# A change to a kernel

A Trainium2 kernel in Tile for eight cores. Each change is traced through the code before it is run; then its result is given, and at the end why.

## The inputs

From the reference program:

~~~python
D_MODEL = 1024
BATCH = 1
SEQ = 512
DEPTH = 1
GRID_W = 64
CTX_LEN = 256
D_CONV = 1024
CONV_WIDTH = 31
N_HEADS = 8
QK_NOPE = 128
QK_ROPE = 64
V_DIM = 128
Q_LORA = 384
KV_LORA = 256
ROPE_THETA = 10000.0
Q_BLOCK = 128
ATTN_SCALE = (QK_NOPE + QK_ROPE) ** -0.5
D_FF = ((8 * D_MODEL // 3 + 255) // 256) * 256
EPS = 1e-6
_OFF_Q = 2 * D_CONV
_OFF_KV = _OFF_Q + Q_LORA
_OFF_KR = _OFF_KV + KV_LORA
_OFF_GATE = _OFF_KR + QK_ROPE
D_IN = _OFF_GATE + 2 * D_MODEL
kernel_name = "hybrid_conformer_mla_dit_block"
_first_inputs = setup_float32
_narrow_inputs = setup_float32
~~~

The reference program's inputs, by name, type and shape, before any split over the cores:

~~~text
x: bfloat16 [1, 512, 1024]
c: bfloat16 [1, 1024]
ctx: bfloat16 [1, 256, 1024]
c_ctx: bfloat16 [1024]
w_mod: bfloat16 [1, 1024, 6144]
b_mod: bfloat16 [1, 6144]
g_mix: bfloat16 [1, 1024]
g_ffn: bfloat16 [1, 1024]
w_in: bfloat16 [1, 1024, 4800]
g_q: bfloat16 [1, 384]
g_kv: bfloat16 [1, 256]
w_uq: bfloat16 [1, 384, 1536]
w_ukv: bfloat16 [1, 256, 2048]
w_o_mla: bfloat16 [1, 1024, 1024]
w_dw: bfloat16 [1, 31, 1024]
b_dw: bfloat16 [1, 1024]
ln_g: bfloat16 [1, 1024]
ln_b: bfloat16 [1, 1024]
w_pw: bfloat16 [1, 1024, 1024]
w_out: bfloat16 [1, 1024, 1024]
w_13: bfloat16 [1, 1024, 5632]
w_2: bfloat16 [1, 2816, 1024]
g_final: bfloat16 [1024]
~~~

## The kernel

This version passes the check below.

~~~python
import numpy as np
import concourse.bass as bass
import concourse.tile as tile
from concourse import mybir
BF = mybir.dt.bfloat16
H = mybir.dt.float16
F32 = mybir.dt.float32
AF = mybir.ActivationFunctionType
OP = mybir.AluOpType
AX = mybir.AxisListType
G = [list(range(8))]
P = 128
EPS = 1e-6
SCALE = 192.0 ** -0.5
ALL = ("core_a", "core_b", "hbm")
def input_shard_spec():
    return {
        "x": (None, ("core_a", "core_b"), None), "ctx": (None, ("core_a", "core_b"), None),
        "b_dw": (None, ALL),
        "w_dw": (None, None, ALL), "w_uq": (None, None, ALL), "w_ukv": (None, None, ALL),
    }
def _tables():
    tok = np.arange(512)
    inv = 10000.0 ** (-np.arange(0, 32, 2, dtype=np.float64) / 32.0)
    ang = np.zeros((64, 512))
    sgn = np.zeros((64, 1))
    for i in range(64):
        pos = tok // 64 if i < 32 else tok % 64
        ang[i] = pos * inv[i % 16]
        sgn[i] = -1.0 if (i % 32) < 16 else 1.0
    cs = np.concatenate([np.cos(ang), np.sin(ang) * sgn], axis=0)
    perm = np.zeros((128, 128))
    for i in range(64):
        perm[i, i] = 1.0
        perm[i ^ 16, 64 + i] = 1.0
    dup = np.zeros((128, 128))
    for i in range(64):
        for a in (0, 64):
            for b in (0, 64):
                dup[a + i, b + i] = 1.0
    big = np.concatenate([np.eye(128), perm, dup, cs], axis=1).astype(np.float16)
    flags = np.zeros((8, 128, 4), np.float32)
    for r in range(8):
        m = 1.0 - r % 2
        flags[r, :, 0] = m
        flags[r, :, 1] = 1.0 - m
        flags[r, :, 2] = 1.0 / 384 if r % 2 == 0 else 1.0 / 256
    return big, flags.reshape(1024, 4)
def kernel(tc: tile.TileContext, ins: dict, outs: list) -> None:
    nc = tc.nc
    v, act, pe, gp, sp = nc.vector, nc.scalar, nc.tensor, nc.gpsimd, nc.sync
    from contextlib import ExitStack
    es = ExitStack()
    es.enter_context(nc.allow_non_contiguous_dma("strided weight slices"))
    es.enter_context(nc.allow_low_precision("16-bit activations"))
    big_np, flag_np = _tables()
    cdram = nc.inline_tensor(big_np, name="ctab")
    fdram = nc.inline_tensor(flag_np, name="ftab")
    pool = es.enter_context(tc.sbuf_pool(name="sb", bufs=1))
    share = {"wm01": "B", "h2E0": "B", "wag": "C", "h2E2": "C", "hxE": "A", "yE": "A",
             "wl": "E", "x1E": "E", "yn": "f0", "x2": "f0", "ye": "f1", "h2": "f1",
             "latEx": "L", "wm24": "L", "w2": "w2", "hE0": "kp", "hE1": "krr", "hE2": "kn", "hh0": "vv", "hh1": "xn", "hh2": "cn", "m1": "sg",
             "ot": "w_out", "accP": "m2", "accPb": "uc2", "tmp0": "f0", "tmp1": "f1", "tmp2": "xn", "tmp3": "cn", "riE": "ct", "h2E1": "xt", "h2s": "w_o_mla", "yE": "w_pw", "x1b": "diag"}
    def T(shape, dt, name):
        return pool.tile(shape, dt, name=name, tag=share.get(name, name))
    def xchg(dst, src, stream, pat="R p f -> S p R f", a2a=False):
        with tc.collective(replica_groups=G, shared_outs=[dst], sems=1, stream=stream) as cc:
            (recv,) = cc.sems
            kw = {"rearrange" if a2a else "repeat": pat}
            inc = cc.remote_dma_broadcast_einops(dst, src, remote_sem=recv, **kw)
            cc.wait_inc(recv, inc, acquire=[dst])
    class Group:
        def __init__(self, outs, stream):
            self.cm = tc.collective(replica_groups=G, shared_outs=outs, sems=len(outs), stream=stream)
            self.cc = self.cm.__enter__()
            self.sems = list(self.cc.sems)
        def send(self, dst, src, pat="R p f -> S p R f", a2a=False):
            kw = {"rearrange" if a2a else "repeat": pat}
            sem = self.sems.pop(0)
            inc = self.cc.remote_dma_broadcast_einops(dst, src, remote_sem=sem, **kw)
            self.cc.wait_inc(sem, inc, acquire=[dst])
        def close(self):
            self.cm.__exit__(None, None, None)
    A2A = "R p S f -> S p R f"
    row = lambda ap: ap.flatten().rearrange("(a b) -> a b", b=P)
    ms = tc.manual_schedule(engines={mybir.EngineType.PE, mybir.EngineType.Activation, mybir.EngineType.DVE, mybir.EngineType.SP, mybir.EngineType.Pool})
    es.enter_context(ms)
    I32 = mybir.dt.int32
    epst = T([P, 1], F32, "epst")
    c2 = T([P, 2, 8], BF, "c2")
    xt = T([P, 1024], BF, "xt")
    ct = T([64, 1024], BF, "ct")
    ctab = T([P, 896], H, "ctab")
    vecA = T([61, P], BF, "vecA")
    vecC = T([64, P], BF, "vecC")
    fl = T([P, 4], F32, "fl")
    ident, perm, dup, csq = ctab[:, 0:P], ctab[0:64, P:2 * P], ctab[:, 2 * P:3 * P], ctab[:, 384:896]
    sp.dma_start(out=xt[:], in_=ins["x"][0])
    act.dma_start(out=c2[:, 0, :], in_=ins["c"][0].rearrange("(p k) -> p k", p=P))
    act.dma_start(out=c2[:, 1, :], in_=ins["c_ctx"][:].rearrange("(p k) -> p k", p=P))
    act.dma_start(out=ct[:], in_=ins["ctx"][0])
    act.preload_act_table_set("natural_log_exp_and_others")
    pid = sp.partition_id()
    c_id = pid % 2
    wmv = ins["w_mod"][0].rearrange("(p k) c -> p k c", p=P)
    winv = ins["w_in"][0].rearrange("(k p) c -> p k c", p=P)
    wm01 = T([P, 8, 256], BF, "wm01")
    sp.dma_start(out=wm01[:], in_=wmv[:, :, bass.ds(pid * 256, 256)])
    sp.dma_start(out=vecA[0:48, :], in_=row(ins["b_mod"][:, :]))
    sp.dma_start(out=vecA[48:56, :], in_=row(ins["g_mix"][:, :]))
    sp.dma_start(out=vecA[56:59, :], in_=row(ins["g_q"][:, :]))
    sp.dma_start(out=vecA[59:61, :], in_=row(ins["g_kv"][:, :]))
    sp.dma_start(out=fl[:], in_=fdram[bass.ds(pid * P, P), :])
    wl = T([P, 8, 384], BF, "wl")
    for k in (0, 2):
        sp.dma_start(out=wl[:, k:k + 2], in_=winv[:, k:k + 2, bass.ds(2048 + c_id * 384, 384)])
    v.memset(epst[:], EPS)
    ones = T([P, P], BF, "ones")
    v.memset(ones[:], 1.0)
    ss = T([P, 2], F32, "ss")
    rs = T([P, 2], F32, "rs")
    v.memset(ss[:], 1.0)
    gt = T([P, 3], F32, "gt")
    v.memset(gt[:], 1.0)
    up = T([P, 542], BF, "up")
    gp.memset(up[:], 0.0)
    kp = T([P, 768], H, "kp")
    gp.memset(kp[64:128, 512:768], 0.0)
    pidv = v.partition_id()
    tv = pidv // 2
    cv = pidv % 2
    def rsqrt(dst, src, scale):
        act.activation(dst, src, AF.Ln, scale=scale, bias=epst[:])
        act.activation(dst, dst, AF.Exp, scale=-0.5)
    wz = T([P, 512], BF, "wz")
    v.memset(wz[:], 0.0)
    def warm(n, tag):
        w = pp.tile([P, 512], F32, name="wrm", tag=tag, bufs=1)
        for _ in range(n):
            pe.matmul(w[:], wz[:, 0:P], wz[:], start=True, stop=True)
    psA = tc.psum_pool(name="psA", bufs=1)
    pp = psA.__enter__()
    small = lambda shape, dt, name: pp.tile(shape, dt, name=name, tag="small", bufs=1)
    xn = T([P, 1024], H, "xn")
    cn = T([64, 1024], H, "cn")
    ce = T([P, 16], F32, "ce")
    c2f = c2[:].rearrange("p j k -> p (j k)")
    v.tensor_scalar(ce[:], c2f, -80.0, None, OP.max)
    act.activation(ce[:], ce[:], AF.Exp, scale=-1.0)
    act.dma_start(out=ctab[:], in_=cdram[:, :])
    v.scalar_tensor_tensor(xn[:], xt[:], 1.0, xt[:], OP.mult, OP.mult, accum_out=ss[:, 0:1])
    act.activation(rs[:, 0:1], ss[:, 0:1], AF.Ln, scale=1.0 / 1024, bias=epst[:])
    act.activation(rs[:, 0:1], rs[:, 0:1], AF.Exp, scale=-0.5)
    v.tensor_scalar(ce[:], ce[:], 1.0, None, OP.add)
    v.reciprocal(ce[:], ce[:])
    sc = T([P, 8, 2], BF, "sc")
    v.tensor_tensor(sc[:].rearrange("p k j -> p j k"), ce[:].rearrange("p (j k) -> p j k", j=2), c2[:], OP.mult)
    act.activation(cn[:], ct[:], AF.Square, accum_out=ss[0:64, 1:2])
    act.activation(rs[:, 1:2], ss[:, 1:2], AF.Ln, scale=1.0 / 1024, bias=epst[:])
    act.activation(rs[:, 1:2], rs[:, 1:2], AF.Exp, scale=-0.5)
    v.tensor_scalar(xn[:], xt[:], rs[:, 0:1], None, OP.mult)
    v.tensor_copy(wl[0:1, 4, 0:1], xn[0:1, 0:1])
    sp.dma_start(out=wl[:, 4:8], in_=winv[:, 4:8, bass.ds(2048 + c_id * 384, 384)])
    wag = T([P, 2, 8, P], BF, "wag")
    for i in (1, 0):
        sp.dma_start(out=wag[:, i], in_=winv[:, :, bass.ds(i * 1024 + pid * P, P)])
    warm(4, "lp0")
    mp = small([P, 4], F32, "mp")
    for h in range(2):
        for k in range(8):
            pe.matmul(mp[:, 2 * h:2 * h + 2], wm01[:, k, h * P:(h + 1) * P], sc[:, k, :], start=(k == 0), stop=(k == 7))
    md = T([P, 4], F32, "md")
    v.tensor_copy(md[:], mp[:])
    mdE = T([P, 8, 4], F32, "mdE")
    xchg(mdE[:], md[:], "m")
    v.tensor_scalar(cn[:], ct[:], rs[0:64, 1:2], None, OP.mult)
    sp.dma_start(out=vecC[0:31, :], in_=ins["w_dw"][0])
    sp.dma_start(out=vecC[31:32, :], in_=ins["b_dw"][:, :])
    for i, n in enumerate(["g_ffn", "ln_g", "ln_b"]):
        act.dma_start(out=vecC[32 + 8 * i:40 + 8 * i, :], in_=row(ins[n][:, :]))
    act.dma_start(out=vecC[56:64, :], in_=row(ins["g_final"][:]))
    idb = T([P, P], BF, "idb")
    v.tensor_copy(idb[:], ident)
    xTp = [pp.tile([P, 4, P], H, name=f"xTp{i}") for i in range(2)]
    cTp = [pp.tile([P, 5 - 2 * i, 64], H, name=f"cTp{i}") for i in range(2)]
    for k in range(8):
        pe.transpose(xTp[k // 4][:, k % 4, :], xn[:, k * P:(k + 1) * P], ident)
    vpA = small([P, 61], BF, "vpA")
    pe.transpose(vpA[:], vecA[:], idb[0:61, 0:61])
    vA = T([P, 61], F32, "vA")
    v.tensor_copy(vA[:], vpA[:])
    warm(2, "lp1")
    for k in range(8):
        pe.transpose(cTp[k // 5][:, k % 5, :], cn[:, k * P:(k + 1) * P], ctab[0:64, 0:64])
    warm(2, "lp2")
    b1 = T([P, 8], F32, "b1")
    v.tensor_scalar(b1[:], vA[:, 8:16], 1.0, None, OP.add)
    mdv = mdE[:].rearrange("p r (h j) -> p (r h) j", h=2)
    bc2 = lambda ap: ap.unsqueeze(2).broadcast_to([P, 8, 2])
    tA = T([P, 8, 2], F32, "tA")
    tB = T([P, 8, 2], F32, "tB")
    v.tensor_tensor(tA[:], mdv[:, 8:16, :], bc2(b1[:]), OP.add)
    v.tensor_tensor(tB[:], mdv[:, 0:8, :], bc2(vA[:, 0:8]), OP.add)
    v.tensor_tensor(tA[:], tA[:], bc2(vA[:, 48:56]), OP.mult)
    wuq = T([P, 3, 192], BF, "wuq")
    wukv = T([P, 2, 256], BF, "wukv")
    hx = T([P, 8, 192], H, "hx")
    hxo = T([P, 512], H, "hxo")
    hxE = T([P, 8, 512], H, "hxE")
    wg = T([P, 8, 256], BF, "wg")
    mod_v = lambda out, src, k, j: v.tensor_scalar(out, src, tA[:, k, j:j + 1], tB[:, k, j:j + 1], OP.mult, OP.add)
    mod_a = lambda out, src, k, j: act.activation(out, src, AF.Identity, scale=tA[:, k, j:j + 1], bias=tB[:, k, j:j + 1])
    gr = Group([hxE[:, :, 0:256], hxE[:, :, 256:512]], "h")
    def own_half(i):
        v.tensor_copy(hxo[:, 256 * i:256 * i + 256].rearrange("p (k f) -> p k f", k=4), hx[:, 4 * i:4 * i + 4, bass.ds(cv * 64, 64)])
        gr.send(hxE[:, :, 256 * i:256 * i + 256], hxo[:, 256 * i:256 * i + 256])
    for k in range(4):
        mod_v(hx[:, k, 0:128], xTp[0][:, k, :], k, 0)
        mod_a(hx[:, 4 + k, 0:128], xTp[1][:, k, :], 4 + k, 0)
    own_half(0)
    for k in range(5):
        mod_v(hx[:, k, 128:192], cTp[0][:, k, :], k, 1)
        if k < 3:
            mod_a(hx[:, 5 + k, 128:192], cTp[1][:, k, :], 5 + k, 1)
        if k == 1:
            own_half(1)
    gr.close()
    for w in (wuq[0:1, 0, 0:1], wukv[0:1, 0, 0:1], wg[0:1, 0, 0:1]):
        v.tensor_copy(w, hxo[0:1, 511:512])
    sp.dma_start(out=wukv[:], in_=ins["w_ukv"][0].rearrange("(k p) c -> p k c", p=P))
    sp.dma_start(out=wuq[:], in_=ins["w_uq"][0].rearrange("(k p) c -> p k c", p=P))
    sp.dma_start(out=wg[:, 0:4], in_=winv[:, 0:4, bass.ds(2752 + pid * 256, 256)])
    gs = T([P, 3], F32, "gs")
    v.tensor_copy(gt[:, 0:2], vA[:, 59:61])
    v.tensor_scalar(gt[:], gt[:], fl[:, 1:2], None, OP.mult)
    v.scalar_tensor_tensor(gs[:], vA[:, 56:59], fl[:, 0:1], gt[:], OP.mult, OP.add)
    hxv = hxE[:].rearrange("p r (k f) -> p k r f", k=8)
    lps = [pp.tile([P, 192], F32, name=f"lp{j}", tag=f"lp{j}") for j in range(3)]
    for k in (0, 1, 5, 2, 6, 3, 4, 7):
        for j in range(3):
            pe.matmul(lps[j][:], wl[:, k, j * P:(j + 1) * P], hx[:, k, :], start=(k == 0), stop=(k == 7))
    xrp = pp.tile([P, 8, P], BF, name="xrp", tag="cTp1")
    for k in range(8):
        pe.transpose(xrp[:, k, :], xt[:, k * P:(k + 1) * P], idb[:])
    lsq = T([P, 3, 192], BF, "lsq")
    act.activation(lsq[:, 0, :], lps[0][:], AF.Square)
    act.activation(lsq[:, 1, :], lps[1][:], AF.Square)
    act.activation(lsq[:, 2, :], lps[2][:], AF.Square, scale=fl[:, 0:1])
    lsp = small([P, 192], F32, "lsp")
    for j in range(3):
        pe.matmul(lsp[:], ones[:], lsq[:, j, :], start=(j == 0), stop=(j == 2))
    lr = T([P, 192], F32, "lr")
    lrh = T([P, 192], H, "lrh")
    lr2 = T([P, 192], H, "lr2")
    act.activation(lr[:], lsp[:], AF.Ln, scale=fl[:, 2:3], bias=epst[:])
    act.activation(lrh[:], lr[:], AF.Exp, scale=-0.5)
    lg = T([P, 3, 192], H, "lg")
    for j in range(3):
        v.tensor_scalar(lg[:, j, :], lps[j][:], gs[:, j:j + 1], None, OP.mult)
    latx = T([P, 3, 128], H, "latx")
    latc = T([P, 3, 64], H, "latc")
    latEx = T([P, 8, 384], H, "latEx")
    latEc = T([P, 8, 192], H, "latEc")
    v.tensor_scalar(lr2[:], lrh[:], fl[:, 0:1], fl[:, 1:2], OP.mult, OP.add)
    gr = Group([latEx[:], latEc[:]], "l")
    for dst, e, c0, c1 in ((latx, latEx, 0, 128), (latc, latEc, 128, 192)):
        v.tensor_tensor(dst[:, 0:2, :], lg[:, 0:2, c0:c1], lrh[:, c0:c1].unsqueeze(1).broadcast_to([P, 2, c1 - c0]), OP.mult)
        v.tensor_tensor(dst[:, 2, :], lg[:, 2, c0:c1], lr2[:, c0:c1], OP.mult)
        gr.send(e[:], dst[:].rearrange("p j f -> p (j f)"))
    gr.close()
    us = T([P, 8, 128], BF, "us")
    attE = T([P, 8, 64], BF, "attE")
    gE = T([P, 8, 128], H, "gE")
    md2E = T([P, 32], F32, "md2E")
    gr = Group([us[:, :, 0:64], md2E[:].rearrange("p (r f) -> p r f", r=8), attE[:], gE[:]], "c")
    lvx = latEx[:].rearrange("p (t g) (j f) -> p g j t f", g=2, j=3)
    lvc = latEc[:].rearrange("p (t g) (j f) -> p g j t f", g=2, j=3)
    act.preload_act_table_set("exp_and_others")
    wsq = {n: T([P, 8, 1024], BF, n) for n in ("w_o_mla", "w_pw", "w_out")}
    wm24 = T([P, 8, 512], BF, "wm24")
    w13 = T([P, 8, 2, 384], BF, "w13")
    w2 = T([P, 22, 512], BF, "w2")
    f0 = nc.s_assert_within(pid * 384 - ((pid + 1) // 8) * 256, 0, 2432)
    pieces = {"wg": (wg[0:1, 4, 0:1], wg[:, 4:8], winv[:, 4:8, bass.ds(2752 + pid * 256, 256)]),
              "m24a": (wm24[0:1, 0, 0:1], wm24[:, 0:4], wmv[:, 0:4, bass.ds(2048 + pid * 512, 512)]),
              "m24b": (wm24[0:1, 4, 0:1], wm24[:, 4:8], wmv[:, 4:8, bass.ds(2048 + pid * 512, 512)])}
    for a_, n in (("o", "w_o_mla"), ("p", "w_pw"), ("t", "w_out")):
        wv = ins[n][0].rearrange("(k p) c -> p k c", p=P)
        for i in range(4):
            pieces[f"{a_}{i}"] = (wsq[n][0:1, 2 * i, 0:1], wsq[n][:, 2 * i:2 * i + 2, :], wv[:, 2 * i:2 * i + 2, :])
    w13v = ins["w_13"][0].rearrange("(k p) (h c) -> p k h c", p=P, h=2)
    for i, (k0, k1) in enumerate(((0, 4), (4, 6), (6, 8))):
        for h in range(2):
            pieces[f"f{2 * i + h}"] = (w13[0:1, k0, h, 0:1], w13[:, k0:k1, h, :], w13v[:, k0:k1, h, bass.ds(f0, 384)])
    w2v = ins["w_2"][0].rearrange("(t p) c -> p t c", p=P)
    for m in range(3):
        for i, ts in enumerate((slice(m, m + 10, 3), slice(m + 12, m + 19, 3))):
            for h in range(2):
                pieces[f"d{4 * m + 2 * i + h}"] = (w2[0:1, ts.start, h * 256:h * 256 + 1], w2[:, ts, h * 256:h * 256 + 256],
                                                  w2v[:, ts, bass.ds(c_id * 256 + h * 512, 256)])
    for h in range(2):
        pieces[f"d{12 + h}"] = (w2[0:1, 21, h * 256:h * 256 + 1], w2[:, 21, h * 256:h * 256 + 256], w2v[:, 21, bass.ds(c_id * 256 + h * 512, 256)])
    g, dst, sr = pieces.pop("o1")
    for k in range(2):
        pieces[f"o1{'ab'[k]}"] = (wsq["w_o_mla"][0:1, 2 + k, 0:1], dst[:, k], sr[:, k])
    def load(src, names, gates=9):
        for i, n in enumerate(names.split()):
            g, dst, sr = pieces.pop(n)
            if i < gates:
                v.tensor_copy(g, src)
            sp.dma_start(out=dst, in_=sr)
    load(latc[0:1, 0, 0:1], "wg p0")
    xres = T([P, 8, 64], BF, "xres")
    v.tensor_copy(xres[:], xrp[:, :, bass.ds(cv * 64, 64)])
    gps = pp.tile([P, 512], F32, name="gps", tag="xTp0")
    aps = pp.tile([P, 512], F32, name="aps", tag="xTp1")
    sg = T([P, 512], F32, "sg")
    sgt = T([P, 8, 2, 64], H, "sgt")
    for w, p in ((wag[:, 1], gps), (wag[:, 0], aps)):
        for k in range(8):
            pe.matmul(p[:], w[:, k, :], hxv[:, k], start=(k == 0), stop=(k == 7))
        if p is gps:
            vpC = small([P, 64], BF, "vpC")
            pe.transpose(vpC[:], vecC[:], idb[0:64, 0:64])
            act.activation(sg[:], gps[:], AF.Tanh, scale=0.5)
    vC = T([P, 64], F32, "vC")
    v.tensor_copy(vC[:], vpC[:])
    hw = T([P, 31], F32, "hw")
    v.tensor_scalar(hw[:], vC[:, 0:31], 0.5, None, OP.mult)
    lnh = T([P, 16], F32, "lnh")
    v.tensor_scalar(lnh[:], vC[:, 40:56], 0.5, None, OP.mult)
    wur = T([P, 3, 128], BF, "wur")
    v.tensor_copy(wur[:, :, 0:64], wuq[:, :, 128:192])
    for s in range(2):
        for h in range(2):
            d0, s0 = 64 + s * 32 + h * 16, 128 + s * 32 + (1 - h) * 16
            v.tensor_copy(wur[:, :, d0:d0 + 16], wuq[:, :, s0:s0 + 16])
    diag = T([P, 31, P], BF, "diag")
    TA, TD = range(19, 27), range(27, 31)
    for j in range(19):
        if j % 3 == 2:
            act.activation(diag[:, j, :], idb[:], AF.Copy, scale=hw[:, j:j + 1])
        else:
            (gp if j % 3 == 0 and j < 12 else v).tensor_scalar(diag[:, j, :], idb[:], hw[:, j:j + 1], None, OP.mult)
    v.scalar_tensor_tensor(up[:, 15:527], sg[:], 1.0, aps[:], OP.add, OP.mult)
    psA.__exit__(None, None, None)
    psB = tc.psum_pool(name="psB", bufs=1, reuse_waits="tile")
    pp = psB.__enter__()
    PS = lambda: pp.tile([P, 512], F32, name="ps", tag="ps", bufs=2)
    PSS = lambda: pp.tile([P, 1024], F32, name="S", tag="S", bufs=2)
    accP = T([P, 512], F32, "accP")
    accPb = T([P, 512], BF, "accPb")
    tmps = [T([P, 512], F32, f"tmp{i}") for i in range(4)]
    def prod(i):
        j = TA[i]
        act.activation((accP if i == 0 else tmps[i % 4])[:], up[:, j:j + 512], AF.Copy, scale=hw[:, j:j + 1])
        if i:
            gp.tensor_tensor((accPb if i == 7 else accP)[:], accP[:], tmps[i % 4][:], OP.add)
    for i in range(3):
        prod(i)
    cps = []
    def conv(j0, j1):
        for j in range(j0, j1):
            pe.matmul(cps[0][:], diag[:, j, :], up[:, j:j + 512], start=(j == 0), stop=False)
    qn = T([P, 512], H, "qn")
    qr = T([P, 512], H, "qr")
    kn = T([P, 768], H, "kn")
    krr = T([P, 768], H, "krr")
    vv = T([P, 6, P], H, "vv")
    ckv = T([P, 2, 256], H, "ckv")
    p0 = PS()
    pe.matmul(p0[:], perm, lvx[0:64, 1, 2, :, :], start=True, stop=True)
    v.tensor_tensor(kp[:, 0:512], p0[:], csq, OP.mult)
    load(kp[0:1, 0:1], "p1")
    p3 = PS()
    for j in range(3):
        pe.matmul(p3[:], wur[:, j, :], lvx[:, 0, j, :, :], start=(j == 0), stop=(j == 2))
    v.scalar_tensor_tensor(qr[:], p3[:], SCALE, csq, OP.mult, OP.mult)
    v.tensor_copy(kp[0:64, 512:768].rearrange("p (t f) -> p t f", t=4), lvc[0:64, 1, 2, :, :])
    p1 = PSS()
    for j in range(2):
        pe.matmul(p1[:, 0:512], wukv[:, j, 0:128], lvx[:, 1, j, :, :], start=(j == 0), stop=(j == 1))
    for j in range(2):
        pe.matmul(p1[:, 512:768], wukv[:, j, 0:128], lvc[:, 1, j, :, :], start=(j == 0), stop=(j == 1))
    act.activation(kn[:], p1[:, 0:768], AF.Copy)
    prod(3)
    p5 = PSS()
    pe.matmul(p5[:, 0:512], dup, kp[:, 0:512], start=True, stop=True)
    pe.matmul(p5[:, 512:768], dup, kp[:, 512:768], start=True, stop=True)
    p2 = PS()
    for j in range(3):
        pe.matmul(p2[:], wuq[:, j, 0:128], lvx[:, 0, j, :, :], start=(j == 0), stop=(j == 2))
    act.activation(qn[:], p2[:], AF.Copy, scale=SCALE)
    v.tensor_copy(krr[:, 0:512], p5[:, 0:512])
    v.tensor_copy(krr[:, 512:768], p5[:, 512:768])
    v.tensor_copy(ckv[:].rearrange("p j (t f) -> p j t f", t=4), lvc[:, 1, 0:2, :, :])
    load(qr[0:1, 0:1], "p2 p3")
    cps.append(pp.tile([P, 512], F32, name="cp", tag="cp"))
    p6 = PSS()
    for t in range(6):
        for j in range(2):
            lhs = lvx[:, 1, j, t, :] if t < 4 else ckv[:, j, (t - 4) * P:(t - 3) * P]
            pe.matmul(p6[:, t * P:(t + 1) * P], lhs, wukv[:, j, 128:256], start=(j == 0), stop=(j == 1))
    act.activation(vv[:].rearrange("p t d -> p (t d)"), p6[:, 0:768], AF.Copy)
    gps2 = {}
    def gates(h, k0, k1):
        if k0 == 0:
            gps2[h] = pp.tile([P, 512], F32, name="gp", tag="cp") if h == 2 else PSS()
        for k in range(k0, k1):
            pe.matmul(gps2[h][:, 0:512], wg[:, k, h * P:(h + 1) * P], hxv[:, k], start=(k == 0), stop=(k == 7))
    def sigm(h):
        act.activation(sgt[:, :, h, :], gps2[h][:, 0:512].rearrange("p (s f) -> p s f", s=8), AF.Tanh, scale=0.5)
    accD = T([P, 512], F32, "accD")
    def tap(eng, acc, j, first):
        if first:
            eng.tensor_scalar(acc[:], up[:, j:j + 512], hw[:, j:j + 1], None, OP.mult)
        else:
            eng.scalar_tensor_tensor(acc[:], up[:, j:j + 512], hw[:, j:j + 1], acc[:], OP.mult, OP.add)
    att = T([P, 512], BF, "att")
    nm = T([P, 4], F32, "nm")
    sm = T([P, 4], F32, "sm")
    Ss, prs, pTs = {}, {}, {}
    def scores(t):
        qs = slice(t * P, (t + 1) * P)
        S = Ss[t] = PSS()
        for n0, n1 in ((0, 512), (512, 768)):
            pe.matmul(S[:, n0:n1], qn[:, qs], kn[:, n0:n1], start=True, stop=False)
            pe.matmul(S[:, n0:n1], qr[:, qs], krr[:, n0:n1], start=False, stop=True)
    def smax(t):
        v.reduce_max(nm[:, t:t + 1], Ss[t][:, 0:768], axis=AX.X, negate=True)
        prs[t] = pool.tile([P, 768], H, name="pr", tag="pr", bufs=3)
        act.activation(prs[t][:], Ss[t][:, 0:768], AF.Exp, bias=nm[:, t:t + 1], accum_out=sm[:, t:t + 1])
    def snorm(t):
        v.reciprocal(sm[:, t:t + 1], sm[:, t:t + 1])
        v.tensor_scalar(prs[t][:], prs[t][:], sm[:, t:t + 1], None, OP.mult)
    def trans(t):
        pT = pp.tile([P, 6, P], H, name="pT", tag="pT", bufs=1)
        for j in range(6):
            pe.transpose(pT[:, j, :], prs[t][:, j * P:(j + 1) * P], ident)
        pTs[t] = pool.tile([P, 6, P], H, name="pTs", tag="pTs", bufs=2)
        act.activation(pTs[t][:], pT[:], AF.Copy)
    os = {}
    def values(t, part=None):
        if part is not True:
            os[t] = PS()
            for j in range(6):
                pe.matmul(os[t][:, 0:P], vv[:, j, :], pTs[t][:, j, :], start=(j == 0), stop=(j == 5))
        if part is not False:
            v.tensor_copy(att[:, t * P:(t + 1) * P], os[t][:, 0:P])
    B64 = lambda ap, n=8: ap.unsqueeze(1).broadcast_to([P, n, 64])
    K2 = [slice(0, 4), slice(4, 8)]
    uc = T([P, 512], BF, "uc")
    mean = T([P, 64], F32, "mean")
    msq = T([P, 64], F32, "msq")
    var = T([P, 64], F32, "var")
    rstd = T([P, 64], F32, "rstd")
    yn = T([P, 8, 64], F32, "yn")
    ye = T([P, 8, 64], F32, "ye")
    yv = T([P, 8, 64], BF, "yv")
    lnk = lambda c, i: lnh[:, c + 4 * i:c + 4 * i + 4].unsqueeze(2).broadcast_to([P, 4, 64])
    def ln_step(n, i):
        b, op = ((B64(rstd[:], 4), OP.mult), (lnk(0, i), OP.mult), (lnk(8, i), OP.add))[n]
        v.tensor_tensor(yn[:, K2[i]], yn[:, K2[i]], b, op)
    prod(4)
    scores(0)
    smax(0)
    scores(1)
    prod(5)
    load(nm[0:1, 0:1], "m24a")
    smax(1)
    load(nm[0:1, 1:2], "m24b")
    prod(6)
    conv(0, 6)
    tap(v, accD, TD[0], True)
    tap(v, accD, TD[1], False)
    scores(2)
    snorm(0)
    load(sm[0:1, 0:1], "o0")
    prod(7)
    act.preload_act_table_set("natural_log_exp_and_others")
    smax(2)
    conv(6, 11)
    snorm(1)
    load(sm[0:1, 1:2], "o1a", 1)
    tap(v, accD, TD[2], False)
    tap(v, accD, TD[3], False)
    conv(11, 19)
    pe.matmul(cps[0][:], idb[:], accPb[:], start=False, stop=True)
    v.scalar_tensor_tensor(uc[:], cps[0][:], vC[:, 31:32], accD[:], OP.add, OP.add)
    gr.send(us[:, :, 0:64], uc[:].rearrange("p (s f) -> p s f", s=8), A2A, True)
    load(uc[0:1, 0:1], "o1b o2 o3", 1)
    trans(0)
    scores(3)
    smax(3)
    trans(1)
    values(0)
    snorm(2)
    mp2 = PS()
    for q in range(4):
        for k in range(8):
            pe.matmul(mp2[:, q:q + 1], wm24[:, k, q * P:(q + 1) * P], sc[:, k, 0:1], start=(k == 0), stop=(k == 7))
    md2 = T([P, 4], F32, "md2")
    v.tensor_tensor(us[:, :, 64:128], us[:, :, 0:64], us[:, :, 0:64], OP.mult)
    load(us[0:1, 0, 64:65], "t0 t1 t2")
    stp = PS()
    for k in range(8):
        pe.matmul(stp[:, 0:128], ones[:], us[:, k, :], start=(k == 0), stop=(k == 7))
    v.tensor_scalar(mean[:], stp[:, 0:64], 1.0 / 1024, None, OP.mult)
    v.tensor_tensor(msq[:], mean[:], mean[:], OP.mult)
    v.scalar_tensor_tensor(var[:], stp[:, 64:128], 1.0 / 1024, msq[:], OP.mult, OP.subtract)
    v.tensor_scalar(var[:], var[:], 0.0, None, OP.max)
    for i in range(2):
        gp.tensor_tensor(yn[:, K2[i]], us[:, K2[i], 0:64], B64(mean[:], 4), OP.subtract)
    rsqrt(rstd[:], var[:], 1.0)
    gates(0, 0, 8)
    values(1)
    trans(2)
    act.preload_act_table_set("exp_and_others")
    snorm(3)
    trans(3)
    values(2)
    gates(1, 0, 8)
    v.tensor_copy(md2[:], mp2[:, 0:4])
    for n in range(3):
        for i in range(2):
            ln_step(n, i)
    values(3, False)
    for i in range(2):
        act.activation(ye[:, K2[i]], yn[:, K2[i]], AF.Tanh)
        v.scalar_tensor_tensor(yv[:, K2[i]], ye[:, K2[i]], 1.0, yn[:, K2[i]], OP.add, OP.mult)
    values(3, True)
    gr.send(attE[:], att[:].rearrange("p (s f) -> p s f", s=8), A2A, True)
    sigm(0)
    sigm(1)
    gr.send(gE[:], sgt[:].rearrange("p s h f -> p s (h f)"), A2A, True)
    load(sgt[0:1, 7, 1, 63:64], "t3 f0 f1")
    act.preload_act_table_set("natural_log_exp_and_others")
    gr.send(md2E[:].rearrange("p (r f) -> p r f", r=8), md2[:])
    gr.close()
    def proj(w, rhs, ms, alloc=None):
        p = (alloc or PS)()
        for i, m in enumerate(ms):
            for k in range(8):
                pe.matmul(p[:, i * 64:(i + 1) * 64], w[:, k, m * P:(m + 1) * P], rhs[:, k, :], start=(k == 0), stop=(k == 7))
        return p[:, 0:len(ms) * 64].rearrange("p (m f) -> p m f", f=64)
    gv = gE[:].rearrange("p r (h f) -> p (r h) f", h=2)
    m1 = T([P, 8, 64], F32, "m1")
    m2 = T([P, 8, 64], F32, "m2")
    mg = T([P, 8, 64], BF, "mg")
    yc = proj(wsq["w_pw"], yv, range(8), PSS)
    v.scalar_tensor_tensor(m2[:], gv[:, 0:8, :], 1.0, yc, OP.add, OP.mult)
    load(m2[0:1, 0, 0:1], "f2 f3 f4 f5", 1)
    for k0, k1 in ((0, 4), (4, 6), (6, 8)):
        ks = slice(k0, k1)
        ym = proj(wsq["w_o_mla"], attE, range(k0, k1), PSS if k0 == 0 else PS)
        v.scalar_tensor_tensor(m1[:, ks], gv[:, 8 + k0:8 + k1, :], 1.0, ym, OP.add, OP.mult)
        v.tensor_tensor(mg[:, ks], m2[:, ks], m1[:, ks], OP.add)
    mod = T([P, 32], F32, "mod")
    v.tensor_tensor(mod[:], md2E[:], vA[:, 16:48], OP.add)
    mx2 = T([P, 8], F32, "mx2")
    v.tensor_scalar(mx2[:], mod[:, 0:8], 0.5, None, OP.mult)
    A2 = T([P, 8], F32, "A2")
    v.scalar_tensor_tensor(A2[:], mod[:, 16:24], 1.0, vC[:, 32:40], OP.add, OP.mult)
    x1 = T([P, 8, 64], F32, "x1")
    x1q = T([P, 8, 64], BF, "x1q")
    sh = T([P, 8], BF, "sh")
    v.tensor_copy(sh[:], mod[:, 8:16])
    QS = [(0, 4), (4, 6), (6, 8)]
    hb = [T([P, (k1 - k0) * 64], BF, f"hb{i}") for i, (k0, k1) in enumerate(QS)]
    h2E = [T([P, 8, (k1 - k0) * 64], BF, f"h2E{i}") for i, (k0, k1) in enumerate(QS)]
    riE = T([P, 8, 64], F32, "riE")
    gr = Group([e[:] for e in h2E] + [riE[:]], "x0")
    for i, (k0, k1) in enumerate(QS):
        n = k1 - k0
        xo = (PSS if i < 2 else PS)()
        pe.matmul(xo[:, 0:n * 64], wz[:, 0:P], wz[:, 0:n * 64], start=True, stop=False)
        for k in range(8):
            for m in range(k0, k1):
                pe.matmul(xo[:, (m - k0) * 64:(m - k0 + 1) * 64], wsq["w_out"][:, k, m * P:(m + 1) * P], mg[:, k, :], start=False, stop=(k == 7 and m == k1 - 1))
        for k in range(k0, k1):
            c = slice((k - k0) * 64, (k - k0 + 1) * 64)
            v.scalar_tensor_tensor(x1[:, k], xo[:, c], mx2[:, k:k + 1], xres[:, k], OP.mult, OP.add)
            act.activation(hb[i][:, c], x1[:, k], AF.Copy, scale=A2[:, k:k + 1])
        gr.send(h2E[i][:], hb[i][:])
    act.activation(x1q[:], x1[:], AF.Square)
    bws = pp.tile([P, 12], F32, name="bw", tag="cp")
    bwh = T([P, 6], F32, "bwh")
    bwS = T([P, 6], F32, "bwS")
    MC = [(0, 128), (128, 256), (256, 384)]
    def bias(i):
        for m, (m0, m1_) in enumerate(MC):
            for h in range(2):
                c = 6 * i + 2 * m + h
                for k in range(4 * i, 4 * i + 4):
                    pe.matmul(bws[:, c:c + 1], w13[:, k, h, m0:m1_], sh[:, k:k + 1], start=(k % 4 == 0), stop=(k % 4 == 3))
    bias(0)
    warm(4, "pT")
    bias(1)
    v.tensor_copy(bwh[:], bws[:, 0:6])
    v.tensor_tensor(bwS[:], bwh[:], bws[:, 6:12], OP.add)
    rp = PS()
    for k in range(8):
        pe.matmul(rp[:, 0:64], ones[:], x1q[:, k, :], start=(k == 0), stop=(k == 7))
    ri = T([P, 64], F32, "ri")
    rsqrt(ri[:], rp[:, 0:64], 1.0 / 1024)
    gr.send(riE[:], ri[:])
    gr.close()
    load(ri[0:1, 0:1], "d0 d1 d2 d3 d4 d5 d6 d7", 1)
    x1b = T([P, 4, 2, 256], BF, "x1b")
    act.preload_act_table(AF.Silu)
    for t in range(4):
        act.activation(x1b[:, t].rearrange("p c (h f) -> p c h f", h=2), x1[:].rearrange("p (h c j) f -> p c h (j f)", h=2, c=2), AF.Copy)
    psB.__exit__(None, None, None)
    psC = tc.psum_pool(name="psC", bufs=1, reuse_waits="tile")
    pp = psC.__enter__()
    ab = {m: [pp.tile([P, 512], F32, name=f"ab{m}{h}", tag=f"b{2 * m + h}") for h in range(2)] for m in (2, 0, 1)}
    rvs = [h2E[i][:].rearrange("p r (k f) -> p k r f", k=k1 - k0) for i, (k0, k1) in enumerate(QS)]
    h2s = T([P, 8, 8, 64], BF, "h2s")
    def hidden(m):
        m0, m1_ = MC[m]
        steps = [(h, k) for h in range(2) for k in range(8)] if m == 2 else [(h, k) for i in range(3) for h in range(2) for k in range(*QS[i])]
        for h, k in steps:
            i = (k >= 4) + (k >= 6)
            pe.matmul(ab[m][h][0:m1_ - m0, :], w13[:, k, h, m0:m1_], h2s[:, k] if m == 2 else rvs[i][:, k - QS[i][0]],
                      start=(k == 0), stop=(k == 7))
    rif = riE[:].rearrange("p r f -> p (r f)")
    def scaled(eng, ks):
        for k in ks:
            i = (k >= 4) + (k >= 6)
            eng.tensor_tensor(h2s[:, k], rvs[i][:, k - QS[i][0]], riE[:], OP.mult)
    hidden(0)
    hidden(1)
    scaled(v, (0, 1))
    scaled(gp, (4, 5, 6, 7))
    hE = [T([P, 8, 128], BF, f"hE{m}") for m in range(3)]
    x1E = T([P, 8, 256], BF, "x1E")
    gr = Group([hE[0][:], hE[1][:], x1E[:], hE[2][:]], "x1")
    for m, (m0, m1_) in enumerate(MC):
        n = m1_ - m0
        ta = pool.tile([P, 512], F32, name="ta", tag="accD", bufs=1)
        tb = pool.tile([P, 512], F32, name="tb", tag="m2", bufs=1)
        sa = pool.tile([P, 512], BF, name="sa", tag="sa", bufs=1)
        if m < 2:
            v.tensor_tensor(ta[0:n], ab[m][0][0:n, :], rif[0:n], OP.mult)
            v.tensor_tensor(tb[0:n], ab[m][1][0:n, :], rif[0:n], OP.mult)
        else:
            ta, tb = ab[m]
        act.activation(sa[0:n], ta[0:n, :], AF.Silu, bias=bwS[0:n, 2 * m:2 * m + 1])
        hh = T([P, 4, 2, 128], BF, f"hh{m}")
        r4 = lambda ap: ap.rearrange("p (t f) -> p t f", t=4)
        v.scalar_tensor_tensor(hh[0:n, :, 0, :], r4(tb[0:n, :]), bwS[0:n, 2 * m + 1:2 * m + 2], r4(sa[0:n]), OP.add, OP.mult)
        v.tensor_copy(hh[0:n, :, 1, :], hh[0:n, :, 0, :])
        gr.send(hE[m][0:n], hh[0:n].rearrange("p t c f -> p (t c) f"), A2A, True)
        if m == 0:
            load(hh[0:1, 0, 1, 0:1], "d8 d9 d10 d11 d12 d13", 1)
            scaled(v, (2, 3))
            hidden(2)
        if m == 1:
            gr.send(x1E[:], x1b[:].rearrange("p t c f -> p (t c) f"), A2A, True)
        if m == 2:
            act.preload_act_table_set("natural_log_exp_and_others")
    gr.close()
    x1P = T([P, 2, 4, 64], BF, "x1P")
    v.tensor_copy(x1P[:].rearrange("p c k f -> p c (k f)"), x1E[:, bass.ds(2 * tv, 2), :])
    m5s = T([P, 4], F32, "m5s")
    gf = T([P, 4], F32, "gf")
    v.tensor_copy(m5s[:].rearrange("p (h j) -> p h j", h=2), mod[:, 24:32].rearrange("p (h e) -> p h e", h=2)[:, :, bass.ds(2 * cv, 2)])
    v.tensor_copy(gf[:].rearrange("p (h j) -> p h j", h=2), vC[:, 56:64].rearrange("p (h e) -> p h e", h=2)[:, :, bass.ds(2 * cv, 2)])
    z = [pp.tile([P, P], F32, name=f"z{j}", tag=f"b{j}") for j in range(4)]
    TILES = [range(7), range(8), (0, 1, 2, 3, 4, 5, 7)]
    def down(j, m0, m1_):
        for m in range(m0, m1_):
            for r in TILES[m]:
                t = 3 * r + m if r < 7 else 19 + m
                pe.matmul(z[j][:], w2[:, t, j * P:(j + 1) * P], hE[m][:, r, :], start=(t == 0), stop=(m == 2 and r == 7))
    x2 = T([P, 4, P], F32, "x2")
    x2q = T([P, 4, P], BF, "x2q")
    yf = T([P, 4, P], BF, "yf")
    s1p = pp.tile([P, 1], F32, name="s1p", tag="s1p")
    yp = [pp.tile([P, n, P], BF, name=f"yp{i}", tag=t) for i, (n, t) in enumerate(((1, "yp"), (1, "b4"), (1, "b5"), (1, "b0")))]
    ys = T([P, 512], BF, "ys")
    yE = T([P, 8, 512], BF, "yE")
    s1 = T([P, 1], F32, "s1")
    s1E = T([P, 8, 1], F32, "s1E")
    gr = Group([yE[:, :, 0:P], yE[:, :, P:2 * P], s1E[:], yE[:, :, 2 * P:3 * P], yE[:, :, 3 * P:]], "x2")
    def resid(j):
        v.scalar_tensor_tensor(x2[:, j].rearrange("p (c f) -> p c f", c=2), z[j][:].rearrange("p (c f) -> p c f", c=2),
                               m5s[:, j:j + 1], x1P[:, :, j, :], OP.mult, OP.add)
    def scale(j):
        act.activation(yf[:, j], x2[:, j], AF.Copy, scale=gf[:, j:j + 1])
    def square(j):
        if j < 3:
            gp.tensor_tensor(x2q[:, j], x2[:, j], x2[:, j], OP.mult)
        else:
            act.activation(x2q[:, j], x2[:, j], AF.Square)
    def sums(j):
        pe.matmul(s1p[:], x2q[:, j], ones[:, 0:1], start=(j == 0), stop=(j == 3))
    def turn(j):
        pe.transpose(yp[j][:, 0, :], yf[:, j], idb[:])
        v.tensor_copy(ys[:, j * P:(j + 1) * P], yp[j][:, 0, :])
    def send(j):
        gr.send(yE[:, :, j * P:(j + 1) * P], ys[:, j * P:(j + 1) * P])
    for j, m in ((0, 0), (1, 0), (0, 1), (1, 1), (2, 0), (2, 1), (3, 0), (0, 2)):
        down(j, m, m + 1)
    resid(0)
    scale(0)
    square(0)
    down(3, 1, 2)
    down(1, 2, 3)
    resid(1)
    turn(0)
    send(0)
    scale(1)
    square(1)
    down(2, 2, 3)
    resid(2)
    scale(2)
    square(2)
    down(3, 2, 3)
    resid(3)
    turn(1)
    send(1)
    square(3)
    scale(3)
    for j in range(3):
        sums(j)
    turn(2)
    sums(3)
    v.tensor_copy(s1[:], s1p[:])
    gr.send(s1E[:], s1[:])
    send(2)
    turn(3)
    send(3)
    gr.close()
    fr = T([P, 4], F32, "fr")
    v.reduce_sum(fr[:], s1E[:].rearrange("p (t c) o -> p t (c o)", c=2), axis=AX.X)
    rsqrt(fr[:], fr[:], 1.0 / 1024)
    ot = T([P, 4, 1024], BF, "ot")
    ov = outs[0][0].rearrange("(t p) d -> p t d", p=P)
    for i in range(2):
        c = slice(256 * i, 256 * i + 256)
        d = slice(512 * i, 512 * i + 512)
        for t in (0, 3, 1, 2):
            src = yE[:, 2 * t:2 * t + 2, c]
            dst = ot[:, t, d].rearrange("p (c f) -> p c f", c=2)
            if t == 3:
                act.activation(dst, src, AF.Copy, scale=fr[:, t:t + 1])
            else:
                v.tensor_scalar(dst, src, fr[:, t:t + 1], None, OP.mult)
        for t in (0, 1, 3, 2):
            sp.dma_start(out=ov[:, t, d], in_=ot[:, t, d])
    psC.__exit__(None, None, None)
    es.close()
~~~

## The check

Each version is built for the chip and then run in the instruction-level simulator with its race detector on. The run must end, and the outputs must be finite and agree with the reference within bounds. A version can fail by a data race, a semaphore race, a deadlock, NaN or inf, wrong values, a read of memory that it has not written, or a refusal by the build. The simulator fills memory that was never written with NaN and refuses most reads of bytes that still belong to an earlier tile. Tile gives a tile its slot at its first write; tiles of one tag take their slots in the order in which the code first writes them, while other ready work may be reordered; a deadlock over slots is found when the kernel is built. The race detector takes semaphore waits and drains, with what follows from them, as order. Queue order serves between TensorE's matmuls and transposes, except in the row-tile case below; on another engine it does not order a compute instruction's write after an earlier compute instruction's read, whatever the distance. It also counts as data races, when nothing orders them, two engines on one PSUM bank and 32-partition quadrant, reads included; two matmuls from different row tiles of one tiling mode into one bank and quadrant; and two Pool instructions in which different Q7 cores both read or both write the same 16 partitions, the cores being counted from each operand's start partition. A wait on an engine's compute instruction covers its earlier compute instructions. Most reads of SBUF or PSUM bytes last written under another tensor's name are refused, padding included.

## Change 1, to the kernel above

~~~diff
--- before.py
+++ after.py
@@ -336,8 +336,8 @@
             d0, s0 = 64 + s * 32 + h * 16, 128 + s * 32 + (1 - h) * 16
             v.tensor_copy(wur[:, :, d0:d0 + 16], wuq[:, :, s0:s0 + 16])
     diag = T([P, 31, P], BF, "diag")
-    TA, TD = range(19, 27), range(27, 31)
-    for j in range(19):
+    TA, TD = range(20, 27), range(27, 31)
+    for j in range(20):
         if j % 3 == 2:
             act.activation(diag[:, j, :], idb[:], AF.Copy, scale=hw[:, j:j + 1])
         else:
@@ -355,7 +355,7 @@
         j = TA[i]
         act.activation((accP if i == 0 else tmps[i % 4])[:], up[:, j:j + 512], AF.Copy, scale=hw[:, j:j + 1])
         if i:
-            gp.tensor_tensor((accPb if i == 7 else accP)[:], accP[:], tmps[i % 4][:], OP.add)
+            gp.tensor_tensor((accPb if i == 6 else accP)[:], accP[:], tmps[i % 4][:], OP.add)
     for i in range(3):
         prod(i)
     cps = []
@@ -476,7 +476,6 @@
     scores(2)
     snorm(0)
     load(sm[0:1, 0:1], "o0")
-    prod(7)
     act.preload_act_table_set("natural_log_exp_and_others")
     smax(2)
     conv(6, 11)
@@ -484,7 +483,7 @@
     load(sm[0:1, 1:2], "o1a", 1)
     tap(v, accD, TD[2], False)
     tap(v, accD, TD[3], False)
-    conv(11, 19)
+    conv(11, 20)
     pe.matmul(cps[0][:], idb[:], accPb[:], start=False, stop=True)
     v.scalar_tensor_tensor(uc[:], cps[0][:], vC[:, 31:32], accD[:], OP.add, OP.add)
     gr.send(us[:, :, 0:64], uc[:].rearrange("p (s f) -> p s f", s=8), A2A, True)
@@ -495,16 +494,20 @@
     trans(1)
     values(0)
     snorm(2)
-    mp2 = PS()
+    mp2 = pp.tile([P, 512], F32, name="mp2", tag="cp")
     for q in range(4):
         for k in range(8):
             pe.matmul(mp2[:, q:q + 1], wm24[:, k, q * P:(q + 1) * P], sc[:, k, 0:1], start=(k == 0), stop=(k == 7))
     md2 = T([P, 4], F32, "md2")
+    gates(0, 0, 2)
     v.tensor_tensor(us[:, :, 64:128], us[:, :, 0:64], us[:, :, 0:64], OP.mult)
     load(us[0:1, 0, 64:65], "t0 t1 t2")
     stp = PS()
     for k in range(8):
         pe.matmul(stp[:, 0:128], ones[:], us[:, k, :], start=(k == 0), stop=(k == 7))
+    snorm(3)
+    trans(2)
+    values(1)
     v.tensor_scalar(mean[:], stp[:, 0:64], 1.0 / 1024, None, OP.mult)
     v.tensor_tensor(msq[:], mean[:], mean[:], OP.mult)
     v.scalar_tensor_tensor(var[:], stp[:, 64:128], 1.0 / 1024, msq[:], OP.mult, OP.subtract)
@@ -512,23 +515,22 @@
     for i in range(2):
         gp.tensor_tensor(yn[:, K2[i]], us[:, K2[i], 0:64], B64(mean[:], 4), OP.subtract)
     rsqrt(rstd[:], var[:], 1.0)
-    gates(0, 0, 8)
-    values(1)
-    trans(2)
+    gates(0, 2, 8)
     act.preload_act_table_set("exp_and_others")
-    snorm(3)
     trans(3)
-    values(2)
-    gates(1, 0, 8)
-    v.tensor_copy(md2[:], mp2[:, 0:4])
+    values(2, False)
+    gates(1, 0, 4)
     for n in range(3):
         for i in range(2):
             ln_step(n, i)
+    values(2, True)
     values(3, False)
+    gates(1, 4, 8)
     for i in range(2):
         act.activation(ye[:, K2[i]], yn[:, K2[i]], AF.Tanh)
         v.scalar_tensor_tensor(yv[:, K2[i]], ye[:, K2[i]], 1.0, yn[:, K2[i]], OP.add, OP.mult)
     values(3, True)
+    v.tensor_copy(md2[:], mp2[:, 0:4])
     gr.send(attE[:], att[:].rearrange("p (s f) -> p s f", s=8), A2A, True)
     sigm(0)
     sigm(1)
~~~

### Trace

1. The diff, in order.
- `TA` becomes `range(20, 27)`, and the diag loop becomes `range(20)`, so `diag[:, 19, :]` is written.
- `prod`: `accPb` is now written at i == 6.
- `prod(7)` is removed.
- `conv(11, 20)`.
- `mp2` moves from tag `ps` to tag `cp` (same [P,512] F32, one bank).
- `gates(0, 0, 2)` is placed before the `us` square. It takes an `S` tile early.
- `snorm(3)`, `trans(2)` and `values(1)` now follow the `stp` matmuls (tags pT, pTs, ps).
- `gates(0, 2, 8)` replaces the whole gate; the old `values(1)`, `trans(2)`, `snorm(3)` are removed.
- `values(2)` is split; `gates(1)` is split at k = 4; the `md2` copy moves after `values(3, True)`.

2. Taps. The diagonal part covers j = 0..18 before and 0..19 now. `TA` gives i = 0 → 20, i = 3 → 23, i = 6 → 26. `TD` is 27..30. 20 + 7 + 4 = 31, each tap once. For j = 19, 19 % 3 = 1, so the `v` branch writes `diag[:, 19, :]` from `idb` and `hw[:, 19:20]`. That is inside [P,31,P] and inside the 31 columns of `hw`, and has one SBUF tensor input. `conv(11, 20)` runs j = 11..19, with start at j = 0 in `conv(0, 6)` and stop on the `accPb` matmul. The tap split is complete.

3. Is `accPb` written before PE reads it? The calls left are `prod(0..2)`, `prod(3)`, `prod(4)`, `prod(5)`, `prod(6)`. At i = 0, act writes `accP`; i = 1..5 add tmps[1], [2], [3], [0], [1]; i = 6 adds tmps[2] into `accPb`. `prod(6)` stands before `conv(0, 6)`, and the matmul with `accPb[:]` after `conv(11, 20)`. The old `i == 7` name is gone, and no call reaches TA[7]. All four tmps are still written (tmp0 by i = 4), so `yn` on f0, `ye` on f1 and the hh tiles on xn and cn still follow a tile with known accessors. This closes.

4. Does `mp2` on `cp` collide with the convolution bank? `cp` has one slot. Its first tile, `cps[0]`, ends with `v.scalar_tensor_tensor(uc[:], cps[0][:], ...)`, well before `mp2` in program order. The first `mp2` matmul therefore waits for that read, which itself needs only earlier PE, act and gp work. The third tile is `bws`, written after the x0 sends; it waits for `v.tensor_copy(md2[:], mp2[:, 0:4])`, printed before `attE` is sent. Neither wait looks forward in the code. Within the bank, four q groups run one after another with `start=(k == 0)`; the Trainium skill's PSUM page says a first matmul clears bits over the bank but not the data, so columns 0..2 survive. Only after the last group does `v` read. The tag size stays 2 KiB, so the pool still holds 2 + 4 + 1 + 1 banks.

5. The `ps` slots, two of them. Order of first writes: p0 a, p3 b, p2 a, os0 b, stp a, os1 b, os2 a, os3, then the later proj tiles.
- stp needs p2's release, by the `qn` copy on act, long before.
- os1 needs the `att` copy of `values(0)`, earlier on `v`.
- os2 needs `mean` and `var`, both readers of stp. On `v` they come after the copy of `values(1)`, which waits for os1 matmuls. PE issues os1 after stp and before os2, so os1 does not wait for them.
- os3 needs the `values(1)` copy and `mean` and `var`, all earlier on `v`.

Could PE wait at os2 while `v` waits for something after os2 on PE? Before `var`, `v` needs only the us square, smax(3), os1 and stp. No cycle.

6. The `S` slots, two of them. Order: p1, p5, p6, S0, S1, S2, S3, gate 0, gate 1, yc, first ym. Gate 0 now starts at `gates(0, 0, 2)` and needs S2 released, which `smax(2)` does before it. Gate 1 needs S3, released by `smax(3)` on act after `scores(3)`; act reaches it after the `trans(0)` copy, with nothing later required. `yc` needs `sigm(0)` and the first `ym` needs `sigm(1)`, both earlier on act. Each gate's sum occupies its own bank while stp, os1, pT and os2 write others. k runs 0, 1 then 2..7, with start only at 0 and stop only at 7; for gate 1, 0..3 then 4..7. `k0 == 0` allocates exactly once per gate.

7. pT has one slot and pTs two. `trans(2)` now precedes `values(1)`. pT of t = 2 needs the copy of `trans(1)` on act. `pTs[2]` takes the slot of `pTs[0]`, read last by `values(0)` on PE, already issued. `pTs[3]` needs `values(1)`, issued before `trans(3)`. `prs[2]` was normalised by `snorm(2)` ahead of mp2, and `prs[3]` by `snorm(3)` ahead of `trans(3)`. Was `trans(2)` perhaps stuck behind the exchange of `us`? PE reaches it after stp, which waits for `v`'s square of the arrived `us`; the send of `us` came from `uc` earlier and needs none of this.

8. act order: copy of trans(1), copy of trans(2), Ln and Exp of `rstd`, copy of trans(3), Tanh. Ln needs `var` on `v`, which needs os1, whose input `pTs[1]` is earlier on act. The copy of trans(3) needs PE past `gates(0, 2, 8)`, free of anything later on act. Then `ln_step` on `v` needs `rstd` and the Pool subtract; `values(2, True)` needs os2; Tanh needs the ln steps. The exp set is loaded after `rstd`, so the Ln stays inside its own set.

9. Split `values`. `part False` does only the matmuls, `True` only the copy, so each of `values(2)` and `values(3)` fills its 128 columns of `att` once, all before the `attE` send. `md2` is written by `v` before its send, which is last in the group. The semaphore order us, attE, gE, md2E matches the list of outputs as before.

10. Weighing: the convolution sum is intact, and every moved tile waits only on work printed before it. The riskiest new access is the `mp2` write into the lone `cp` bank; `uc`'s read before it and the `md2` copy before `bws` close it. The forecast is that the version passes, with residual risk in slot cycles.

Verdict before the run: it passes the check (chance of passing: 88 in 100).

### Result

The version passed the check.

## Why change 1 passed

A near version deadlocked:

~~~text
concourse.bass_interp.DeadlockException: Deadlock detected!
Tile ps_712 (needed by I-713, InstMatmult from kernel.py::447) is waiting for a slot of tag 'ps' (without tag= or offset=, a tile's tag is its name) of pool 'psB' (bufs=2); all of that tag's slots are held by ps_648, ps_692.
If the tiles on a line above must be live at the same time, raise bufs= for their tag or give some of them another tag.
Core 0, ins I-714, InstMatmult from kernel.py::447 deadlocked waiting for instruction I-713, InstMatmult from kernel.py::447 to start in instruction I-714
[cut]
~~~

From that version to this one:

~~~diff
--- before.py
+++ after.py
@@ -495,5 +495,5 @@
     values(0)
     snorm(2)
-    mp2 = PS()
+    mp2 = pp.tile([P, 512], F32, name="mp2", tag="cp")
     for q in range(4):
         for k in range(8):
~~~

`mp2` is held from its first matmul until `v.tensor_copy(md2[:], mp2[:, 0:4])`, which now stands after `values(3, True)`. The version stays alive because of `mp2 = pp.tile([P, 512], F32, name="mp2", tag="cp")`, the only line in which the near version differs.

There, `mp2 = PS()` took one of the two `ps` slots and `stp = PS()` the other. `values(1)` then needed a third `ps` tile. `stp` is freed only after `mean` and `var` are computed, and both stand on `v` behind the `att` copy of `values(1)`, which waits for those very matmuls. `mp2` is freed later still. The message fits: `ps_712` waits for tag `ps`, held by `ps_648` and `ps_692`. It does not name them, but line 447 is the matmul in `values`, and if tiles and instructions are numbered in one count in code order, 648, 692 and 712 fall exactly on `mp2`, `stp` and `os[1]`.

With `mp2` on `cp`, `stp` holds only one of the two `ps` slots, and the other is free for `os[1]` once the `values(0)` copy has released `os[0]`. The one `cp` slot is free because `uc` has read `cps[0]`, and `bws` comes after the `md2` copy.

In the original kernel `mp2` was in `ps`, but `values(1)` stood after `mean` and `var`, so `stp` could be released first. The two slots of the `ps` tag come from the code (`bufs=2`) and the message; a slot is released only when every access of its tile is done.

On a chip. No chip run of this version is shown, and a pass in the simulator leaves that open.

The trace in hindsight. Step 5 decided it: with `mp2` gone, `os[1]` needs only the release of `os[0]` by the `values(0)` copy.
Step 9 is false: "matches the list of outputs": the list is `us`, `md2E`, `attE`, `gE`, while sends go `us`, `attE`, `gE`, `md2E`. This is harmless, since each `wait_inc` acquires its own `dst`, and the change does not touch it.
Step 4 is false: "needs only earlier PE, act and gp work": `uc` also reads `accD` and `vC`, written by `v`. Its "written after the x0 sends" is also inexact: `bws` follows the three `h2E` sends but precedes the `riE` send of that group, which is harmless here.
Step 5 is false: "needs only the us square, smax(3), os1 and stp": `v` also copies `os[0]` there.
Step 5's slot for `os[2]` is a guess; the `values(1)` copy frees `os[1]`'s slot before `mean`. The pass settles the doubt over slot cycles.

To carry over. When a change delays the last read of a pooled tile and moves later work on that tag forward, list which tiles hold the tag's slots at each first write, and check that at least one holder's release is not queued behind a reader of the waiting tile.
